# A change to a kernel

A Trainium2 kernel in raw Bass. Each change is traced through the code before it is run; then its result is given, and at the end why.

## The inputs

From the reference program:

~~~python
D_MODEL = 1024
BATCH = 1
SEQ = 512
DEPTH = 2
CHUNK = 64
HEAD_DIM = 64
ROPE_THETA = 10000.0
RMS_EPS = 1e-6
A_Q_HEADS = 8
A_KV_HEADS = 2
A_WINDOW = 128
A_WINDOW_CHUNKS = A_WINDOW // CHUNK
B_HEADS = 4
B_LEFT_CHUNKS = 8
REL_CLIP = 128
C_HEADS = 4
C_BLOCK = 128
D_FF = 2816
CONV_WIDTH = 3
A_Q = A_Q_HEADS * HEAD_DIM
A_KV = A_KV_HEADS * HEAD_DIM
B_HD = B_HEADS * HEAD_DIM
C_HD = C_HEADS * HEAD_DIM
IN_SPLITS = [A_Q, A_KV, A_KV, B_HD, B_HD, B_HD, C_HD, C_HD, C_HD, C_HEADS]
N_IN = sum(IN_SPLITS)
N_BRANCH = 3
kernel_name = "hybrid_gated_swa_chunkrel_fox_convglu"
_drawn_inputs = setup_inputs
def setup_inputs(seed: int = 0) -> dict:
    key = jax.random.key(seed)
    ks = jax.random.split(key, 20)
    f32 = jnp.float32
    def nrm(k, shape, scale):
        return jax.random.normal(k, shape, f32) * scale
    L = DEPTH
    return {
        "x": nrm(ks[0], (BATCH, SEQ, D_MODEL), 1.0),
        "norm1_g": 1.0 + nrm(ks[1], (L, D_MODEL), 0.02),
        "w_in": nrm(ks[2], (L, D_MODEL, N_IN), D_MODEL ** -0.5),
        "b_f": 3.0 + nrm(ks[3], (L, C_HEADS), 0.5),
        "sinks": nrm(ks[4], (L, A_Q_HEADS), 0.5),
        "rel_bias": nrm(ks[5], (L, B_HEADS, 2 * REL_CLIP + 1), 0.1),
        "w_gate": nrm(ks[6], (L, D_MODEL, N_BRANCH * D_MODEL), D_MODEL ** -0.5),
        "b_gate": nrm(ks[7], (L, N_BRANCH * D_MODEL), 0.02),
        "w_br_a": nrm(ks[8], (L, A_Q, D_MODEL), A_Q ** -0.5),
        "w_br_b": nrm(ks[9], (L, B_HD, D_MODEL), B_HD ** -0.5),
        "w_br_c": nrm(ks[10], (L, C_HD, D_MODEL), C_HD ** -0.5),
        "w_out": nrm(ks[11], (L, D_MODEL, D_MODEL), D_MODEL ** -0.5),
        "norm2_g": 1.0 + nrm(ks[12], (L, D_MODEL), 0.02),
        "w_up": nrm(ks[13], (L, D_MODEL, 2 * D_FF), D_MODEL ** -0.5),
        "conv_w": nrm(ks[14], (L, CONV_WIDTH, 2 * D_FF), CONV_WIDTH ** -0.5),
        "conv_b": nrm(ks[15], (L, 2 * D_FF), 0.02),
        "w_down": nrm(ks[16], (L, D_FF, D_MODEL), D_FF ** -0.5),
        "final_g": 1.0 + nrm(ks[17], (D_MODEL,), 0.02),
    }
def setup_inputs(seed=0):
    import zlib
    import numpy as np
    out = dict(_drawn_inputs(seed))
    spreads = {}
    factors = {'norm1_g': 5.404,
     'sinks': 8.0,
     'rel_bias': 6.722,
     'b_gate': 8.0,
     'norm2_g': 2.786,
     'final_g': 2.873}
    for name, (base, spread) in spreads.items():
        noise = np.random.default_rng([zlib.crc32(name.encode()), seed]).standard_normal(out[name].shape)
        drawn = base * np.exp(spread * noise) if base else spread * noise
        out[name] = __import__('jax').numpy.asarray(drawn.astype(out[name].dtype))
    for name, factor in factors.items():
        out[name] = (out[name] * factor).astype(out[name].dtype)
    return out
~~~

## The kernel

This version passes the check below. Parts that the changes do not touch are left out, as marked.

~~~python
from contextlib import ExitStack
import concourse.bass as bass
import numpy as np
from concourse import mybir
F32 = mybir.dt.float32
F32R = mybir.dt.float32r
ACT = mybir.ActivationFunctionType
ALU = mybir.AluOpType
P = 128
L = 2
S = 512
D = 1024
C = D // P
T = S // P
HD = 64
Q_SCALE = HD ** -0.5
EPS = 1e-6
# ... lines 18 to 23 stand in the diff
NEG = -1e30
LOWEST = -3e38
RAW = 4
# ... lines 27 to 39 left out
Q_WIN = {0: 0, 1: 1, 2: 2, 3: 3, 6: 4, 7: 5, 12: 6, 13: 7}
K_WIN = {4: 0, 8: 1, 9: 2, 14: 3, 15: 4}
V_WIN = {5: 0, 10: 1, 11: 2, 16: 3, 17: 4}
# ... lines 43 to 49 stand in the diff
SPLIT_QK = [[("q", p, s, s) for s in range(2)] +
            [("k", max(0, p - 3), s, to) for s in range(2) for to in (s, 1 - s) if p == 0 or p >= A_PAIRS]
            for p in range(PAIRS)]
# ... lines 53 to 56 left out
def steps_per_unit():
    n = [0] * NMIX
    left = NSTEP + 3
    for u in range(NMIX):
        if u < 7:
            want = 0
        elif u < 18:
            want = 3
        elif u < 26:
# ... lines 66 to 74 left out
def groups_of_mixer():
    ahead, inside, g = {}, {}, 0
    for u, unit in enumerate(MIX):
        ahead[u] = []
# ... lines 79 to 87 stand in the diff
        n = 2 if unit[0] == "proj" else 1
        inside[u] = list(range(g, g + n))
        g += n
    return ahead, inside, g
AHEAD, INSIDE, GMIX = groups_of_mixer()
NBANK = 4
assert GMIX % NBANK == 0 and NMIX % SPL == 0 and NUP % RAW == 0 and NDOWN % RAW == 0
def const_array():
    i, j = np.arange(P)[:, None], np.arange(2 * P)[None, :]
# ... lines 97 to 103 stand in the diff
    parts["mask_b"] = np.where(j[:, :P] // chunk <= i // chunk, 0.0, NEG)
    parts["mask_c"] = np.concatenate([np.zeros((P, S - P)), np.where(j[:, :P] <= i, 0.0, NEG)], 1)
    spread = np.zeros((P, 2, 2, P))
    spread1 = np.zeros((P, 2))
    for f in range(4):
        for part in range(2):
            spread[f, 0, part, 32 * f + part] = 1.0
            spread[f, 1, part, 32 * f + 2 + part] = -1.0
            spread1[32 * f + 2 + part, 0] = spread1[32 * f + part, 1] = 1.0
    parts["spread"] = spread.reshape(P, 4 * P)
    parts["spread1"] = spread1
# ... lines 115 to 121 stand in the diff
def rotary_table():
    inv = np.float32(10000.0) ** (-np.arange(0, HD, 2, dtype=np.float32) / np.float32(HD))
    ang = np.arange(S, dtype=np.float32)[None, :] * inv.astype(np.float32)[:, None]
    rows = np.tile(ang, (P // (HD // 2), 1)).astype(np.float64)
    return np.stack([np.cos(rows), np.sin(rows)], 1).astype(np.float32)
# ... lines 127 to 145 left out
class Signal:
    def __init__(self, sem, per_layer, head=0):
        self.sem, self.per_layer, self.head = sem, per_layer, head
    def at(self, layer, n):
        return layer * self.per_layer + (n + 1 + self.head)
def build(nc, A):
    with ExitStack() as ctx:
        def sb(name, shape, dt=F32):
            return ctx.enter_context(nc.sbuf_tensor(name, shape, dt))
        def ps(name):
            return ctx.enter_context(nc.psum_tensor(name, [P, S], F32))
        def sem(name):
            return ctx.enter_context(nc.semaphore(name))
        def signal(name, per_layer, head=0):
            return Signal(sem(name), per_layer, head)
        h = sb("h", [P, C, S])
        hg = sb("hg", [P, 2, C, S], F32R)
        act2 = sb("act2", [P, HALVES[0], 2, S], F32R)
        q = sb("q", [P, C, S])
        k = sb("k", [P, 5, S])
# ... lines 166 to 169 left out
        rt = sb("rt", [P, S])
        tab = sb("tab", [P, 2, S])
        f_rows = sb("f_rows", [P, 2, S], F32R)
        spread = sb("spread", [4, 2, 2, P], F32R)
        rel = sb("rel", [P, 4, S])
        prob = [sb(f"prob{i}", [P, S]) for i in range(3)]
        probT = [sb(f"probT{i}", [P, S]) for i in range(2)]
        tmp = [sb(f"tmp{i}", [P, S]) for i in range(2)]
        consts = sb("consts", [P, CONST_COLS])
# ... lines 179 to 185 stand in the diff
        conv = sb("conv", [P, L * 2 * FF * 4])
        small = sb("small", [P, 3 * C + 9])
# ... lines 188 to 193 left out
        nmx = sb("nmx", [P, 4])
        sums = sb("sums", [P, 4])
# ... lines 196 to 203 stand in the diff
        relr = k[0:8, 2, 0:2 * REL_CLIP + 1]
        sq = probT
# ... lines 206 to 214 left out
        HP = S + 2
        pads = q[:, :, :].rearrange("p c s -> p (c s)")[:, 0:4 * HP].rearrange("p (i s) -> p i s", i=4)
        hpad = [[pads[:, 2 * i + j, :] for j in range(2)] for i in range(2)]
        cv = [[k[:, 2 * i + j, :] for j in range(2)] for i in range(2)]
        th = [v[:, j].rearrange("p t d -> p (t d)") for j in range(2)]
        bank = [ps(f"dense{i}") for i in range(NBANK)]
# ... lines 221 to 228 left out
        rel_in = sem("rel_in")
        rel_out = sem("rel_out")
        ext_ready = sem("ext_ready")
# ... lines 232 to 234 left out
        relrow_in = sem("relrow_in")
        x_turned = sem("x_turned")
# ... lines 237 to 243 stand in the diff
        hg_lo = signal("hg_lo", 2 * C, C)
        sq_done = signal("sq_done", 2 * C, C)
# ... lines 246 to 248 left out
        rt_done = signal("rt_done", 2)
# ... lines 250 to 269 left out
        v_done = signal("v_done", 5)
        aug = signal("aug", 2)
        half_b = signal("half_b", 1)
        rel_m = signal("rel_m", 4)
# ... lines 274 to 292 left out
        pad0 = signal("pad0", 1)
# ... lines 294 to 307 left out
        dsl = bass.ds
        past_wait = {e: sem(f"past_wait_{e}") for e in ("sp", "dve", "pool")}
# ... lines 310 to 312 left out
        def gain(row, m):
            return gains[:, dsl(row * C + m, 1)]
        def cpar(l, chunk, what):
            return conv[:, dsl(l * (2 * FF * 4) + chunk * 4 + what, 1)]
# ... lines 317 to 320 left out
        def raw_value_ffn(l, f, s):
            return 16 * RAW_PER_LAYER[s] * l + (16 * (RAW_AT_FFN[s] + 1) + 4 * (f - s))
# ... lines 323 to 329 stand in the diff
                elif u_[0] == "gate":
                    freed[g_] = (gate_x, u_[1] * C + u_[2])
                elif u_[0] == "proj":
                    e_ = u_[1] * C + 2 * u_[2] + i_
                    freed[g_] = (summed, e_) if u_[1] == 0 else (prod, e_ - C)
                else:
                    freed[g_] = (h_new, u_[1])
# ... lines 337 to 348 left out
        def _(sp):
            x_tiles = A["x"][0].rearrange("(t p) d -> p t d", p=P)
            w_first = A["w_first"].rearrange("l (c p) n -> l p c n", p=P)
            for i in range(4):
                sp.dma_start(x_in[:, :, i * 2 * P:(i + 1) * 2 * P],
                             x_tiles[:, :, i * 2 * P:(i + 1) * 2 * P]).then_inc(x_in_s[i], 16)
                if i == 1:
                    sp.dma_start(raw[:, 0, :].rearrange("p (c n) -> p c n", n=P), w_first[0]).then_inc(raw_in[0], 16)
# ... lines 357 to 368 left out
            def load_mixer(l, n):
                u, s = MIX[n], raw_slot(n)
                wait_alone(sp, "sp", w_lo.sem, w_lo.at(l, n - RAW))
                here = dsl(l, 1)
                if u[0] == "win" and u[1] < A_PAIRS:
                    dst = slot(s, 0, P, P, SLOT)
                    for a in range(2):
                        col = (u[1] + A_PAIRS * a) * HD
                        sp.dma_start(dst[:, :, a * HD:(a + 1) * HD],
                                     one(w_in[here, :, :, col:col + HD])).then_inc(raw_in[s], 16)
                elif u[0] == "win":
                    sp.dma_start(slot(s, 0, P, P, SLOT),
                                 one(w_in[here, :, :, u[1] * P:(u[1] + 1) * P])).then_inc(raw_in[s], 16)
                elif u[0] == "gate":
                    col = u[1] * D + u[2] * P
                    sp.dma_start(slot(s, 0, P, P, SLOT),
                                 one(w_gate[here, :, :, col:col + P])).then_inc(raw_in[s], 16)
                elif u[0] == "proj" and u[1] == 0:
                    for a in range(2):
                        sp.dma_start(slot(s, a * HD, (a + 1) * HD, 2 * P, unit_cols(u)),
                                     w_br[0][here, a, :, :, u[2] * 2 * P:(u[2] + 1) * 2 * P]
                                     .rearrange("l p c n -> p (l c) n")).then_inc(raw_in[s], 16)
                elif u[0] == "proj":
                    sp.dma_start(slot(s, 0, P, 2 * P, unit_cols(u)),
                                 one(w_br[u[1]][here, :, :, u[2] * 2 * P:(u[2] + 1) * 2 * P])).then_inc(raw_in[s], 16)
                else:
                    sp.dma_start(slot(s, 0, P, P, SLOT),
                                 one(w_out[here, :, :, u[1] * P:(u[1] + 1) * P])).then_inc(raw_in[s], 16)
            def load_next_first(l):
                wait_alone(sp, "sp", w_lo.sem, w_lo.at(l, UNITS - RAW))
                sp.dma_start(slot(0, 0, P, P, SLOT), one(w_first[dsl(l + 1, 1)])).then_inc(raw_in[0], 16)
            def load_up(l, f, s, col):
                back = RAW if not isinstance(f, int) or f >= 2 else 2
                wait_alone(sp, "sp", w_lo.sem, w_lo.at(l, NMIX + f - back))
                sp.dma_start(slot(s, 0, P, P, SLOT),
                             one(w_up[dsl(l, 1), :, :, dsl(col, P)])).then_inc(raw_in[s], 16)
# ... lines 405 to 408 left out
            def load_down(l, half):
                part_k = HALVES[half] // 2
                for u, m, part in down_order(half):
                    f = DOWN0[half] + u
                    s = f % RAW
                    wait_alone(sp, "sp", w_lo.sem, w_lo.at(l, NMIX + f - RAW))
                    c0 = PAIR0[half] + part * part_k
                    sp.dma_start(slot(s, 0, P, P, part_k * P),
                                 one(w_down[dsl(l, 1), :, c0:c0 + part_k, m * P:(m + 1) * P])).then_inc(raw_in[s], 16)
            def load_layer_head(l):
                wait_alone(sp, "sp", scores.sem, scores.at(l, -1))
                sp.dma_start(tab[:, :, :], A["rotary"]).then_inc(tab_in, 16)
                wait_alone(sp, "sp", wf_lo_s.sem, wf_lo_s.at(l, -1))
# ... lines 422 to 431 stand in the diff
                        load_mixer(l, n)
                    if n == 0:
                        load_layer_head(l)
                    if n == 3:
                        load_rel(l)
                for half in range(2):
                    for j in range(2):
                        load_up_pair(l, half, j, j)
                    with sp.Fori(1, HALVES[half] // 2) as it:
# ... lines 441 to 444 left out
            for i in range(2 * T):
                sp.wait_ge(o_fin_a if i % 2 else o_fin_v, i // 2 + 1)
                t, half = i // 2, i % 2
                sp.dma_start(A["out"][0, t * P:(t + 1) * P, half * S:(half + 1) * S],
                             out_st[:, t, half * S:(half + 1) * S]).then_inc(stored, 16)
            sp.wait_ge(stored, 2 * T * 16)
        @block.tensor
        def _(pe):
            mm = nc.tensor.matmul
            pe.sem_inc(used.sem, used.head)
            pe.sem_inc(turned.sem, turned.head)
            pe.sem_inc(pv.sem, pv.head)
            pe.sem_inc(scores.sem, scores.head)
            pe.sem_inc(v_turn.sem, v_turn.head)
            pe.wait_ge(ident_in, 16)
            for c in range(C):
# ... lines 461 to 464 left out
                for t in range(T):
                    last = nc.tensor.transpose(bank[c % 4][:, t * P:(t + 1) * P], x_in[:, t, c * P:(c + 1) * P],
                                               ident[:, :])
                last.then_inc(x_turned, 1)
            pe.wait_ge(const_in, 32)
            def split_mm(out, col, s, xhi, xlo, start, stop, m=P):
                a, b = whi[:, s, col:col + m], wlo[:, s, col:col + m]
                mm(out, a, xhi, start=start, stop=False)
                mm(out, a, xlo, start=False, stop=False)
                return mm(out, b, xhi, start=False, stop=stop)
            def bank_free(l, g):
                if g < NBANK:
                    pe.wait_ge(h_new.sem, h_new.at(l, g - NBANK))
                else:
                    sig, e = freed[g - NBANK]
                    pe.wait_ge(sig.sem, sig.at(l, e))
            def mean_squares(l, e):
                pe.wait_ge(ssum_done.sem, ssum_done.at(l, e * C - 1))
                mm(bank_t[:, :], mean, ssum[:, :], start=True, stop=True).then_inc(ms.sem, 1)
            def step_scores(l, i):
# ... lines 485 to 490 left out
                if s == 0 and t == 0:
                    pe.wait_ge(qk_lo.sem, qk_lo.at(l, QK_AT[p + 1] - 1))
                    if forget:
                        pe.wait_ge(aug.sem, aug.at(l, 1))
# ... lines 495 to 504 left out
            def step_turn(l, i):
                pe.wait_ge(s_norm.sem, s_norm.at(l, i))
                pe.wait_ge(p_t.sem, p_t.at(l, i - 1))
                if i == 0:
                    pe.wait_ge(v_done.sem, v_done.at(l, 0))
                for j in range(width(i) // P):
                    last = nc.tensor.transpose(bank_t[:, j * P:(j + 1) * P], prob[i % 3][:, j * P:(j + 1) * P],
                                               ident[:, :])
                last.then_inc(turned.sem, 1)
            def step_pv(l, i):
# ... lines 515 to 519 left out
                if (t, s) == (0, 0):
                    pe.wait_ge(v_done.sem, v_done.at(l, vc))
                nk = width(i) // P
                for j in range(nk):
                    last = mm(bank_y[s * HD:(s + 1) * HD, t * P:(t + 1) * P],
# ... lines 525 to 534 left out
            def turn_v(l, c, out):
                pe.wait_ge(qkv.sem, qkv.at(l, [i for i in V_WIN if V_WIN[i] == c][0]))
                for t in range(T):
                    last = nc.tensor.transpose(out[:, t * P:(t + 1) * P], vt[:, t * P:(t + 1) * P], ident[:, :])
                return last
            def ahead(l, n):
                if n == F_AT:
                    pe.wait_ge(wf_lo_s.sem, wf_lo_s.at(l, 0))
                    pe.wait_ge(rms.sem, rms.at(l, 0))
                    for c in range(C):
                        mm(bank_t[0:4, :], wf_hi[:, c, :], hg[:, 0, c, :], start=c == 0, stop=False)
                        mm(bank_t[0:4, :], wf_hi[:, c, :], hg[:, 1, c, :], start=False, stop=False)
                        last = mm(bank_t[0:4, :], wf_lo[:, c, :], hg[:, 0, c, :], start=False, stop=c == C - 1)
# ... lines 548 to 550 left out
                    turn_v(l, 0, bank_t).then_inc(v_turn.sem, 1)
                for kind, c, g in AHEAD[n]:
                    bank_free(l, g)
# ... lines 554 to 563 stand in the diff
                        mm(bank[g % 4][:, :], spread[:, c, 0, :], f_part[0], start=True, stop=False)
                        mm(bank[g % 4][:, :], spread[:, c, 1, :], f_part[1], start=False, stop=True).then_inc(group.sem, 1)
            def mixer_tiles(u):
# ... lines 567 to 574 left out
            def mixer_unit(l, n):
# ... lines 576 to 580 left out
                for i, (gi, col, xhi, xlo, start, stop) in enumerate(tiles):
# ... lines 582 to 589 left out
                    last = split_mm(bank[INSIDE[n][gi] % 4][:, :], col, s, xhi, xlo, start, stop)
                    if stop:
                        last.then_inc(used.sem if i == len(tiles) - 1 else group.sem, 1)
# ... lines 593 to 596 left out
            def up_unit(l, s, bank_wait, b, first=False):
                sig, e = bank_wait
                pe.wait_ge(sig.sem, sig.at(l, e))
                for c in range(C):
                    if first:
                        pe.wait_ge(hg_lo.sem, hg_lo.at(l, c))
                    last = split_mm(bank[b][:, :], c * P, s, hg[:, 0, c, :], hg[:, 1, c, :], c == 0, c == C - 1)
                last.then_inc(used.sem, 1)
            def up_pair(l, half, j, jj, first):
                f = UP0[half] + 2 * j
                for i in range(2):
                    pe.wait_ge(w_lo.sem, w_lo.at(l, NMIX + f + i))
                    lead = first and half == 0
                    if not isinstance(j, int) or j >= 2:
                        before = (hp, 2 * (PAIR0[half] + j) + i - NBANK)
                    else:
                        before = (h_mid if half else h_new, C - NBANK + 2 * j + i)
# ... lines 614 to 646 left out
            pe.wait_ge(ssum_done.sem, ssum_done.at(L, -1))
            for t in range(T):
                last = mm(bank_t[:, t:t + 1], ssum[:, t * P:(t + 1) * P], mean[:, 0:1], start=True, stop=True)
            last.then_inc(ms.sem, 1)
            for i in range(2 * T):
# ... lines 652 to 656 left out
                for c in range(4):
                    last = nc.tensor.transpose(bank[i % 4][:, c * P:(c + 1) * P],
                                               h[:, 4 * half + c, t * P:(t + 1) * P], ident[:, :])
                last.then_inc(t_fin, 1)
        @block.scalar
        def _(act):
            fn = nc.scalar.activation
            act.sem_inc(p_t.sem, p_t.head)
            act.sem_inc(gate_t.sem, gate_t.head)
# ... lines 666 to 689 left out
            def root(l, e):
                act.wait_ge(ms.sem, ms.at(l, e))
                fn(rt[:, :], bank_t[:, :], ACT.Sqrt, bias=eps).then_inc(rms.sem, 1)
            act.dma_start(ident, A["consts"][:, 0:P]).then_inc(ident_in, 16)
            act.dma_start(gains[:, :], A["gains"]).then_inc(gains_in, 16)
            act.dma_start(relr, A["rel_rev"]).then_inc(rel_in, 16)
            act.dma_start(consts[:, P:], A["consts"][:, P:]).then_inc(const_in, 16)
            act.dma_start(conv[:, :], A["conv"]).then_inc(const_in, 16)
            act.wait_ge(gains_in, 16)
# ... lines 699 to 705 stand in the diff
            def forget_abs(l):
                act.wait_ge(small_in, 16 * l + 16)
# ... lines 708 to 718 left out
            def split_qk_hi(l, item):
                kind, c, s, to = item
                unit = {v: u for u, v in (Q_WIN if kind == "q" else K_WIN).items()}[c]
                act.wait_ge(qkv.sem, qkv.at(l, unit))
                r = slice(s * HD, (s + 1) * HD)
                if kind == "q":
# ... lines 725 to 727 left out
            def step_exp(l, i):
# ... lines 729 to 731 left out
                if p < A_PAIRS:
                    head = p + A_PAIRS * s
                    fn(sink_e[:, r:r + 1], small[:, 3 * C + head:3 * C + head + 1], ACT.Exp, bias=nmx[:, r:r + 1])
# ... lines 735 to 753 left out
            def rotate(l, n):
# ... lines 755 to 759 left out
                for r in range(4):
                    src, sign = (r + 1, -scale) if r % 2 == 0 else (r - 1, scale)
                    last = fn(rot[32 * r:32 * r + 32, :], bank[g % 4][32 * src:32 * src + 32, :], ACT.Copy, scale=sign)
# ... lines 763 to 787 left out
                   bias=cpar(l, i * FF + pair, 3)).then_inc(tap2.sem, 1)
            def up_pair(l, half, j, jj, before):
# ... lines 790 to 795 stand in the diff
                if before:
                    gated(l, half, j - 1, 1 - jj)
            def gated(l, half, j, jj):
# ... lines 799 to 803 left out
                fn(act2[:, dsl(j, 1), 0, :].rearrange("p c s -> p (c s)"), th[jj], ACT.Copy).then_inc(glu_hi.sem, 1)
            with act.Fori(0, L) as l:
                for n in range(NMIX):
# ... lines 807 to 810 left out
                    if n == 0:
                        act.wait_ge(wf_in, 16 * l + 16)
                        fn(wf_hi[:, :, :], wf[:, :, :], ACT.Copy).then_inc(wf_hi_s.sem, 1)
                        root(l, 0)
# ... lines 815 to 828 left out
                        attention_step(l, STEP0[n] + i)
                after(l, NMIX - 1)
# ... lines 831 to 838 stand in the diff
                            up_pair(l, half, it * 2 + jj, jj, True)
                    cols = HALVES[half] // 2 * P
# ... lines 841 to 855 left out
            act.wait_ge(ms.sem, ms.at(L, 0))
            fn(stat[:, 0, :], bank_t[:, 0:T], ACT.Sqrt, bias=eps).then_inc(rms.sem, 1)
            act.wait_ge(rrms_fin, 1)
            for i in range(1, 2 * T, 2):
                act.wait_ge(t_fin, i + 1)
                fn(out_st[:, i // 2, S:2 * S], bank[i % 4][:, :], ACT.Copy, scale=stat[:, 1, i // 2:i // 2 + 1]).then_inc(o_fin_a, 1)
        @block.vector
        def _(dve):
            ve = nc.vector
            dve.sem_inc(w_lo.sem, w_lo.head)
            dve.sem_inc(s_max.sem, s_max.head)
            dve.sem_inc(s_neg.sem, s_neg.head)
            dve.sem_inc(y_lo.sem, y_lo.head)
            dve.sem_inc(wf_lo_s.sem, wf_lo_s.head)
            dve.sem_inc(glu_lo.sem, glu_lo.head)
            def split_lo(l, n, s, r, cols):
# ... lines 872 to 886 stand in the diff
                    ve.scalar_tensor_tensor(out=hg[:, 1, c - 1, :], in0=h[:, c - 1, :], scalar=gain(0, c - 1),
                                            in1=hi_f[:, c - 1, :], op0=ALU.mult, op1=ALU.subtract).then_inc(hg_lo.sem, 1)
# ... lines 889 to 894 stand in the diff
                split_lo(l, NMIX + f, r % SPL, r, cols)
            def norm_lo(l, e, m, row):
# ... lines 897 to 899 left out
            def reciprocal_rms(l, e):
                dve.wait_ge(rms.sem, rms.at(l, e))
                ve.reciprocal(rt[:, :], rt[:, :]).then_inc(rt_done.sem, 1)
            def scale_tables(l):
                dve.wait_ge(rt_done.sem, rt_done.at(l, 0))
# ... lines 905 to 911 left out
            def forget_sum(l):
                dve.wait_ge(f_abs.sem, f_abs.at(l, 0))
                dve.wait_ge(small_in, 16 * l + 16)
                ve.tensor_scalar(f_min[0:4, :], f_lin[0:4, :], small[0:4, 3 * C + 8:3 * C + 9], 0.0,
                                 ALU.add, ALU.min).then_inc(f_mn.sem, 1)
                dve.wait_ge(f_mn.sem, f_mn.at(l, 0))
# ... lines 918 to 923 stand in the diff
            def split_qk_lo(l, n, item):
                kind, c, s, to = item
                r = slice(s * HD, (s + 1) * HD)
                dve.wait_ge(qk_hi.sem, qk_hi.at(l, n))
                if kind == "q":
# ... lines 929 to 934 left out
            def step_max(l, i):
                p, t, s = STEPS[i]
                w, r = width(i), i % 4
                if i == FIRST_B:
                    dve.wait_ge(rel_m.sem, rel_m.at(l, 3))
                if p < A_PAIRS:
                    bias = mask_a[:, 2 * P - w:2 * P]
                elif p < A_PAIRS + B_PAIRS:
                    bias = rel[:, 2 * (p - A_PAIRS) + s, S - w:S]
                else:
                    bias = mask_c[:, S - w:S]
                dve.wait_ge(scores.sem, scores.at(l, i))
                wait_alone(dve, "dve", turned.sem, turned.at(l, i - 3))
                ve.tensor_tensor_reduce(out=prob[i % 3][:, 0:w], in0=bank_s[i % 2][:, 0:w], in1=bias, scale=1.0,
                                        scalar=LOWEST, op0=ALU.add, op1=ALU.max,
                                        accum_out=mx[:, r:r + 1]).then_inc(s_max.sem, 1)
                dve.wait_ge(s_max.sem, s_max.at(l, i))
                if p < A_PAIRS:
                    head = p + A_PAIRS * s
                    if i == 0:
                        dve.wait_ge(small_in, 16 * l + 16)
                    ve.tensor_scalar(nmx[:, r:r + 1], mx[:, r:r + 1], small[:, 3 * C + head:3 * C + head + 1], -1.0,
# ... lines 957 to 959 left out
            def step_norm(l, i):
# ... lines 961 to 963 left out
                if p < A_PAIRS:
                    ve.tensor_tensor(sums[:, r:r + 1], sums[:, r:r + 1], sink_e[:, r:r + 1], ALU.add).then_inc(s_tot.sem, 1)
# ... lines 966 to 974 left out
            def attention_step(l, i):
# ... lines 976 to 981 left out
                for item in qk_items(i - 1):
                    p = (i - 1) // (2 * T) + 1
                    split_qk_lo(l, QK_AT[p] + SPLIT_QK[p].index(item), item)
            def ahead(l, n):
                if n == F_AT:
                    forget_x(l)
                if V_AT.get(n) == 0:
                    dve.wait_ge(v_turn.sem, v_turn.at(l, 0))
                    ve.tensor_copy(v[:, 0].rearrange("p t d -> p (t d)"), bank_t[:, :]).then_inc(v_done.sem, 1)
                for kind, c, g in AHEAD[n]:
# ... lines 992 to 1003 stand in the diff
                u, g = MIX[n], INSIDE[n][0]
                b = bank[g % 4]
# ... lines 1006 to 1009 left out
                if u[0] == "win":
                    i = u[1]
                    if i in ROPE:
# ... lines 1013 to 1020 left out
                        ve.tensor_tensor(dst, dst, rot[:, :], ALU.add).then_inc(qkv.sem, 1)
                    elif i in Q_WIN:
                        ve.scalar_tensor_tensor(out=q[:, Q_WIN[i], :], in0=b[:, :], scalar=Q_SCALE, in1=rt[:, :],
                                                op0=ALU.mult, op1=ALU.mult).then_inc(qkv.sem, 1)
                    elif i in K_WIN:
# ... lines 1026 to 1029 left out
                elif u[0] == "gate":
                    ve.tensor_tensor(tmp[u[2] % 2][:, :], b[:, :], rt[:, :], ALU.mult).then_inc(gate_x.sem, 1)
                elif u[0] == "proj":
                    for i in range(2):
                        m = 2 * u[2] + i
                        e = u[1] * C + m
# ... lines 1036 to 1042 stand in the diff
                        if u[1] == 0:
                            ve.scalar_tensor_tensor(out=acc[m], in0=t[:, :], scalar=1.0, in1=bi[:, :],
                                                    op0=ALU.add, op1=ALU.mult).then_inc(summed.sem, 1)
                        else:
                            ve.scalar_tensor_tensor(out=t[:, :], in0=t[:, :], scalar=1.0, in1=bi[:, :],
                                                    op0=ALU.add, op1=ALU.mult).then_inc(prod.sem, 1)
                            dve.wait_ge(prod.sem, prod.at(l, e - C))
                            ve.tensor_tensor(acc[m], acc[m], t[:, :], ALU.add).then_inc(summed.sem, 1)
# ... lines 1051 to 1056 left out
                else:
                    m = u[1]
                    ve.tensor_tensor(h[:, m, :], h[:, m, :], b[:, :], ALU.add).then_inc(h_new.sem, 1)
                    if m == C - 1:
                        norm_lo(l, m, m, 2 * l + 1)
            def hp_evac(l, half, i, j, jj):
                dve.wait_ge(used.sem, used.at(l, NMIX + UP0[half] + 2 * j + i))
                ve.tensor_tensor(hpad[i][jj][:, 2:HP], bank[2 * jj + i][:, :], rt[:, :], ALU.mult).then_inc(hp.sem, 1)
            def taps(l, half, i, j, jj):
# ... lines 1066 to 1068 left out
                ve.scalar_tensor_tensor(out=cv[i][jj], in0=hpad[i][jj][:, 1:HP - 1], scalar=cpar(l, i * FF + pair, 1),
                                        in1=cv[i][jj], op0=ALU.mult, op1=ALU.add).then_inc(tap1.sem, 1)
                dve.wait_ge(tap1.sem, tap1.at(l, e))
                ve.scalar_tensor_tensor(out=cv[i][jj], in0=hpad[i][jj][:, 0:S], scalar=cpar(l, i * FF + pair, 0),
                                        in1=cv[i][jj], op0=ALU.mult, op1=ALU.add).then_inc(tap0.sem, 1)
            def gated(l, half, j, jj):
# ... lines 1075 to 1077 left out
                ve.scalar_tensor_tensor(out=th[jj], in0=th[jj], scalar=1.0, in1=cv[0][jj],
                                        op0=ALU.add, op1=ALU.mult).then_inc(silu.sem, 1)
# ... lines 1080 to 1083 left out
            def gated_lo(l, half, j, jj):
                pair = PAIR0[half] + j
                dve.wait_ge(glu_hi.sem, glu_hi.at(l, pair))
                to = act2[:, dsl(j, 1), :, :].rearrange("p c i s -> p (c i) s")
                ve.tensor_tensor(to[:, 1, :], th[jj], to[:, 0, :].bitcast(F32), ALU.subtract).then_inc(glu_lo.sem, 1)
            def down_evac(l, half, u, m):
# ... lines 1090 to 1092 left out
                ve.tensor_tensor(h[:, m, :], h[:, m, :], bank[m % NBANK][:, :],
                                 ALU.add).then_inc(h_new.sem if half else h_mid.sem, 1)
            def up_pair(l, half, j, jj, before, before2):
                f = UP0[half] + 2 * j
                if not (half == 0 and isinstance(j, int) and j == 0):
# ... lines 1098 to 1103 stand in the diff
                elif half == 1:
                    down_evac(l, 0, 2 * C - 1, C - 1)
# ... lines 1106 to 1117 stand in the diff
            dve.wait_ge(const_in, 32)
            with dve.Fori(0, L) as l:
                for n in range(NMIX):
# ... lines 1121 to 1124 left out
                    if n == 0:
# ... lines 1126 to 1128 left out
                        reciprocal_rms(l, 0)
# ... lines 1130 to 1133 left out
                        forget_sum(l)
                    if n == F_AT + 4:
# ... lines 1136 to 1141 stand in the diff
                        attention_step(l, STEP0[n] + i)
                    if n == QK_UNIT:
# ... lines 1144 to 1147 left out
                    if n + 1 < NMIX:
                        ahead(l, n + 1)
                for half in range(2):
# ... lines 1151 to 1157 left out
                    for u, m, part in down_order(half):
                        f = DOWN0[half] + u
                        split_lo_ffn(l, f, f % RAW, HALVES[half] // 2 * P)
                        if u == 0:
                            gated_lo(l, half, last - 1, 0)
                            taps(l, half, 0, last, 1)
                            hp_evac(l, half, 1, last, 1)
# ... lines 1165 to 1175 left out
            for c in range(C):
                dve.wait_ge(sq_done.sem, sq_done.at(L, c - C))
                ve.tensor_scalar(h[:, c, :], h[:, c, :], gain(2 * L, c), None, ALU.mult).then_inc(y_fin, 1)
            dve.wait_ge(rms.sem, rms.at(L, 0))
            ve.reciprocal(stat[:, 1, :], stat[:, 0, :]).then_inc(rrms_fin, 1)
            dve.wait_ge(rrms_fin, 1)
            for i in range(0, 2 * T, 2):
                dve.wait_ge(t_fin, i + 1)
                ve.tensor_scalar(out_st[:, i // 2, 0:S], bank[i % 4][:, :], stat[:, 1, i // 2:i // 2 + 1], None,
                                 ALU.mult).then_inc(o_fin_v, 1)
        @block.gpsimd
        def _(pool):
            def add_square(m, ready, own):
                if m == 0:
                    wait_alone(pool, "pool", sq_done.sem, ready)
                    nc.gpsimd.tensor_copy(ssum[:, :], sq[0][:, :]).then_inc(ssum_done.sem, 1)
                else:
                    pool.wait_ge(sq_done.sem, ready)
# ... lines 1194 to 1206 stand in the diff
                        add_square(m, sq_done.at(l, e * C + m), ssum_done.at(l, e * C + m - 1))
def kernel(**inputs):
    import concourse.bacc as bacc
    from concourse.bass_utils import run_bass_kernel_spmd
    a = {name: np.ascontiguousarray(x) for name, x in inputs.items()}
    def chunks(x):
        x = x.reshape(*x.shape[:-1], -1, P)
        return np.moveaxis(x, -1, 0)
    norms = np.stack([a["norm1_g"], a["norm2_g"]], 1).reshape(2 * L, D)
    small = np.zeros((L, P, 3 * C + 9), np.float32)
    small[:, :, 0:3 * C] = np.moveaxis(chunks(a["b_gate"]), 0, 1)
    small[:, :, 3 * C:3 * C + 8] = a["sinks"][:, None, :]
    small[:, 0:4, 3 * C + 8] = a["b_f"]
    conv = np.concatenate([a["conv_w"], a["conv_b"][:, None, :]], 1)
    conv = np.moveaxis(chunks(conv), 2, 3).reshape(P, -1)
    first = np.concatenate([a["w_in"][:, :, h * HD:(h + 1) * HD] for h in (0, A_PAIRS)], 2)
    arrays = {
        "x": a["x"], "w_in": a["w_in"], "w_first": np.concatenate([first, first[:1]], 0), "w_gate": a["w_gate"], "w_br_a": a["w_br_a"], "w_br_b": a["w_br_b"],
        "w_br_c": a["w_br_c"], "w_out": a["w_out"], "w_up": a["w_up"], "w_down": a["w_down"],
        "gains": chunks(np.concatenate([norms, a["final_g"][None]], 0)).reshape(P, -1),
        "conv": conv, "small": small,
        "rel_rev": a["rel_bias"][:, :, ::-1].reshape(L * 4, 2 * REL_CLIP + 1),
# ... lines 1229 to 1232 left out
    for name, x in arrays.items():
        arrays[name] = np.ascontiguousarray(x)
        aps[name] = nc.dram_tensor(f"in_{name}", x.shape, F32, kind="ExternalInput").ap()
    aps["out"] = nc.dram_tensor("out_0", (1, S, D), F32, kind="ExternalOutput").ap()
# ... lines 1237 to 1239 left out
~~~

## The check

Each version is built for the chip and then run in the instruction-level simulator with its race detector on. The run must end, and the outputs must be finite and agree with the reference within bounds. A version can fail by a data race, a semaphore race, a deadlock, NaN or inf, wrong values, a read of memory that it has not written, or a refusal by the build. The simulator fills memory that was never written with NaN and refuses most reads of bytes that still belong to an earlier tile.

## Change 1, to the kernel above

~~~diff
--- before.py
+++ after.py
@@ -18,6 +18,7 @@
 A_PAIRS, B_PAIRS, C_PAIRS = 4, 2, 2
 PAIRS = A_PAIRS + B_PAIRS + C_PAIRS
 REL_CLIP = 128
+EXT = P + S
 D_FF = 2816
 FF = D_FF // P
 HALVES = (12, 10)
@@ -43,7 +44,7 @@
 ROPE = [0, 1, 2, 3, 4]
 V_AT = {7: 0, 12: 1, 13: 2, 18: 3, 19: 4}
 AUG_AT = 15
-REL_AT = [8, 9, 10, 11]
+REL_AT = 10
 F_AT = 2
 STEPS = [(p, t, s) for p in range(PAIRS) for t in range(T) for s in range(2)]
 NSTEP = len(STEPS)
@@ -79,9 +80,6 @@
         if V_AT.get(u, 0) > 0:
             ahead[u].append(("v", V_AT[u], g))
             g += 1
-        if u in REL_AT:
-            ahead[u].append(("rel", REL_AT.index(u), g))
-            g += 1
         if u == AUG_AT:
             ahead[u] += [("aug", 0, g), ("aug", 1, g + 1)]
             g += 2
@@ -97,7 +95,6 @@
     chunk = S // 8
     parts = {}
     parts["ident"] = np.eye(P)
-    parts["flip"] = np.eye(P)[::-1]
     parts["mean"] = np.full((P, P), 1.0 / D)
     age = (i // chunk + 2) - j // chunk
     parts["mask_a"] = np.where((age == 0) | (age == 1), 0.0, NEG)
@@ -115,7 +112,7 @@
     parts["eps"] = np.full((P, 1), EPS)
     return np.concatenate([parts[n] for n in CONST_AT], 1).astype(np.float32)
 CONST_AT, CONST_COLS = {}, 0
-for _name, _n in (("ident", P), ("flip", P), ("mean", P), ("mask_a", 2 * P), ("mask_b", P), ("mask_c", S), ("spread", 4 * P),
+for _name, _n in (("ident", P), ("mean", P), ("mask_a", 2 * P), ("mask_b", P), ("mask_c", S), ("spread", 4 * P),
                   ("spread1", 2), ("eps", 1)):
     CONST_AT[_name] = (CONST_COLS, _n)
     CONST_COLS += _n
@@ -179,7 +176,7 @@
         def const(name):
             at, n = CONST_AT[name]
             return consts[:, at:at + n]
-        ident, flip, mean = const("ident"), const("flip"), const("mean")
+        ident, mean = const("ident"), const("mean")
         mask_a, mask_b, mask_c = const("mask_a"), const("mask_b"), const("mask_c")
         spread1, eps = const("spread1"), const("eps")
         gains = sb("gains", [P, (2 * L + 1) * C])
@@ -196,8 +193,7 @@
         sink_e = sb("sink_e", [P, 4])
         rsum = sb("rsum", [P, 4])
         hi_f = hg[:, 0].bitcast(F32)
-        rel_ext = nc.dram_tensor("rel_ext", [L * 4, 640], F32, kind="Internal").ap()
-        rel_rows = nc.dram_tensor("rel_rows", [L, 4, P, S], F32, kind="Internal").ap()
+        rel_ext = nc.dram_tensor("rel_ext", [L * 4, P, EXT], F32, kind="Internal").ap()
         x_in = q[:, :, :].rearrange("p c s -> p (c s)").rearrange("p (t d) -> p t d", t=T)
         out_st = x_in
         ext = k[0:8, 0:2, :].rearrange("p c s -> p (c s)")
@@ -237,7 +233,7 @@
         w_hi = signal("w_hi", UNITS)
         w_lo = signal("w_lo", UNITS, RAW)
         used = signal("used", UNITS, SPL)
-        group = signal("group", 2 + 4 + 12)
+        group = signal("group", 2 + 12)
         h_mid = signal("h_mid", C)
         h_new = signal("h_new", 2 * C, C)
         hg_hi = signal("hg_hi", 2 * C, C)
@@ -323,7 +319,7 @@
         freed = {}
         for n_, u_ in enumerate(MIX):
             for kind_, c_, g_ in AHEAD[n_]:
-                freed[g_] = ({"v": v_done, "aug": aug, "rel": rel_m}[kind_], c_)
+                freed[g_] = ({"v": v_done, "aug": aug}[kind_], c_)
             for i_, g_ in enumerate(INSIDE[n_]):
                 if u_[0] == "win":
                     freed[g_] = (rope_cos, u_[1]) if u_[1] in ROPE else (qkv, u_[1])
@@ -422,10 +418,14 @@
                 sp.dma_start(wf[:, :, :], one(w_in[dsl(l, 1), :, :, 18 * P:18 * P + 4])).then_inc(wf_in, 16)
                 wait_alone(sp, "sp", gate_t.sem, gate_t.at(l, -1))
                 sp.dma_start(small[:, :], A["small"][dsl(l, 1), :, :].rearrange("l p n -> p (l n)")).then_inc(small_in, 16)
+            def shifted(l, i):
+                head = rel_ext[dsl(l * 4 + i, 1), :, :].rearrange("h q s -> h (q s)")[:, P - 1:P - 1 + P * (EXT - 1)]
+                return head.rearrange("h (q s) -> (h q) s", s=EXT - 1)[:, 0:S]
             def load_rel(l):
                 wait_alone(sp, "sp", s_neg.sem, s_neg.at(l, -1))
-                sp.wait_ge(rel_out, 16 * (1 + L * 4))
-                sp.dma_start(rel[:, :, :], rel_rows[dsl(l, 1), :, :, :].rearrange("l h p s -> p (l h) s")).then_inc(relrow_in, 16)
+                sp.wait_ge(rel_out, 16)
+                for i in range(4):
+                    sp.dma_start(rel[:, i, :], shifted(l, i)).then_inc(relrow_in, 16)
             with sp.Fori(0, L) as l:
                 for n in range(NMIX):
                     if n > 0:
@@ -554,10 +554,6 @@
                     if kind == "v":
                         last = turn_v(l, c, bank[g % 4])
                         last.then_inc(v_turn.sem, 1)
-                    elif kind == "rel":
-                        if c == 0:
-                            pe.wait_ge(relrow_in, 16 * l + 16)
-                        mm(bank[g % 4][:, :], flip, rel[:, c, :], start=True, stop=True).then_inc(group.sem, 1)
                     else:
                         pe.wait_ge(spread_r, 1)
                         pe.wait_ge(f_lo.sem, f_lo.at(l, 0))
@@ -699,7 +695,7 @@
             for c in range(C):
                 gained_hi(c, 0, c + 1)
                 square(c, c + 1, c - 1 if c >= 2 else None)
-                if c == 3:
+                if c == 1:
                     split_hi(0, 0, 0, 0, 16, SLOT)
             act.wait_ge(const_in, 32)
             fn(spread[:, :, :, :].rearrange("p c i n -> p (c i n)"), const("spread")[0:4, :], ACT.Copy).then_inc(spread_r, 1)
@@ -790,6 +786,8 @@
                 f, pair = UP0[half] + 2 * j, PAIR0[half] + j
                 if not (half == 0 and isinstance(j, int) and j == 0):
                     split_hi_ffn(l, f, 2 * jj, SLOT)
+                if half == 0 and isinstance(j, int) and j == 1:
+                    root(l, 1)
                 if before:
                     conv_tap2(l, 0, 1 - jj, pair - 1)
                 split_hi_ffn(l, f + 1, 2 * jj + 1, SLOT)
@@ -831,8 +829,6 @@
                 for half in range(2):
                     last = HALVES[half] - 1
                     up_pair(l, half, 0, 0, False)
-                    if half == 0:
-                        root(l, 1)
                     up_pair(l, half, 1, 1, True)
                     with act.Fori(1, HALVES[half] // 2) as it:
                         for jj in range(2):
@@ -872,15 +868,11 @@
                 dve.wait_ge(w_hi.sem, w_hi.at(l, n))
                 ve.tensor_tensor(wlo[:, s, 0:cols], raw[:, r, 0:cols], whi[:, s, 0:cols].bitcast(F32),
                                  ALU.subtract).then_inc(w_lo.sem, 1)
-            dve.wait_ge(rel_in, 16)
-            ve.tensor_copy(ext[:, 0:383], relr[:, 0:1].to_broadcast([8, 383]))
-            ve.memset(ext[:, 639:640], 0.0)
-            ve.tensor_copy(ext[:, 383:639], relr[:, 0:2 * REL_CLIP]).then_inc(ext_ready, 1)
             dve.wait_ge(gains_in, 16)
             for c in range(C):
                 dve.wait_ge(x_turned, c + 1)
                 ve.tensor_copy(h[:, c, :], bank[c % 4][:, :]).then_inc(h_new.sem, 1)
-                if c == 5:
+                if c == 3:
                     split_lo(0, 0, 0, 0, SLOT)
                 if c > 0:
                     dve.wait_ge(hg_hi.sem, c)
@@ -889,6 +881,10 @@
             dve.wait_ge(hg_hi.sem, C)
             ve.scalar_tensor_tensor(out=hg[:, 1, C - 1, :], in0=h[:, C - 1, :], scalar=gain(0, C - 1),
                                     in1=hi_f[:, C - 1, :], op0=ALU.mult, op1=ALU.subtract).then_inc(hg_lo.sem, 1)
+            dve.wait_ge(rel_in, 16)
+            ve.tensor_copy(ext[:, 0:383], relr[:, 0:1].to_broadcast([8, 383]))
+            ve.memset(ext[:, 639:EXT], 0.0)
+            ve.tensor_copy(ext[:, 383:639], relr[:, 0:2 * REL_CLIP]).then_inc(ext_ready, 1)
             def split_lo_mixer(l, n):
                 split_lo(l, n, n % SPL, raw_slot(n), unit_cols(MIX[n]))
             def split_lo_ffn(l, f, r, cols):
@@ -918,6 +914,10 @@
                 dve.wait_ge(f_log.sem, f_log.at(l, 0))
                 ve.tensor_tensor_scan(f_cum[0:4, :], f_min[0:4, :], f_aux[0:4, :], 0.0,
                                       ALU.add, ALU.subtract).then_inc(f_sum.sem, 1)
+            def mask_rel(l):
+                dve.wait_ge(relrow_in, 64 * l + 64)
+                for i in range(4):
+                    ve.tensor_tensor(rel[:, i, S - P:S], rel[:, i, S - P:S], mask_b, ALU.add).then_inc(rel_m.sem, 1)
             def forget_lo(l):
                 dve.wait_ge(f_hi.sem, f_hi.at(l, 0))
                 ve.tensor_tensor(f_part[1], f_cum[0:4, :], f_part[0].bitcast(F32), ALU.subtract).then_inc(f_lo.sem, 1)
@@ -992,12 +992,8 @@
                     if kind == "v":
                         dve.wait_ge(v_turn.sem, v_turn.at(l, c))
                         ve.tensor_copy(v[:, c].rearrange("p t d -> p (t d)"), bank[g % 4][:, :]).then_inc(v_done.sem, 1)
-                    elif kind == "rel":
+                    else:
                         dve.wait_ge(group.sem, group.at(l, c))
-                        ve.tensor_copy(rel[:, c, 0:S - P], bank[g % 4][:, 0:S - P])
-                        ve.tensor_tensor(rel[:, c, S - P:S], bank[g % 4][:, S - P:S], mask_b, ALU.add).then_inc(rel_m.sem, 1)
-                    else:
-                        dve.wait_ge(group.sem, group.at(l, 4 + c))
                         ve.tensor_scalar(f_rows[:, c, :], bank[g % 4][:, :], spread1[:, c:c + 1], None,
                                          ALU.add).then_inc(aug.sem, 1)
             def after(l, n):
@@ -1036,7 +1032,7 @@
                         bi = bank[INSIDE[n][i] % 4]
                         t = tmp[m % 2]
                         if i == 0:
-                            dve.wait_ge(group.sem, group.at(l, 6 + e // 2))
+                            dve.wait_ge(group.sem, group.at(l, 2 + e // 2))
                         else:
                             dve.wait_ge(used.sem, used.at(l, n))
                         dve.wait_ge(gate_t.sem, gate_t.at(l, e))
@@ -1098,6 +1094,12 @@
                     split_lo_ffn(l, f, 2 * jj, SLOT)
                 if before2:
                     gated_lo(l, half, j - 2, jj)
+                elif before and half == 0:
+                    reciprocal_rms(l, 1)
+                    ve.memset(pads[:, :, 0:2], 0.0).then_inc(pad0.sem, 1)
+                    dve.wait_ge(pad0.sem, pad0.at(l, 0))
+                    dve.wait_ge(rt_done.sem, rt_done.at(l, 1))
+                    hp_evac(l, half, 0, 0, 0)
                 if before:
                     taps(l, half, 0, j - 1, 1 - jj)
                     hp_evac(l, half, 1, j - 1, 1 - jj)
@@ -1106,12 +1108,8 @@
                 split_lo_ffn(l, f + 1, 2 * jj + 1, SLOT)
                 if before:
                     gated(l, half, j - 1, 1 - jj)
-                elif half == 0:
-                    reciprocal_rms(l, 1)
-                    ve.memset(pads[:, :, 0:2], 0.0).then_inc(pad0.sem, 1)
-                    dve.wait_ge(pad0.sem, pad0.at(l, 0))
-                    dve.wait_ge(rt_done.sem, rt_done.at(l, 1))
-                hp_evac(l, half, 0, j, jj)
+                if before or half == 1:
+                    hp_evac(l, half, 0, j, jj)
             def halve_gate_bias(l):
                 dve.wait_ge(small_in, 16 * l + 16)
                 ve.tensor_scalar(gate_b[:, :], small[:, 0:3 * C], 0.5, None, ALU.mult).then_inc(half_b.sem, 1)
@@ -1136,6 +1134,8 @@
                         forget_lo(l)
                     if n - 1 in ROPE:
                         after(l, n - 1)
+                    if n == REL_AT:
+                        mask_rel(l)
                     if n == 9:
                         halve_gate_bias(l)
                     for i in range(N_STEPS[n]):
@@ -1194,13 +1194,10 @@
                     pool.wait_ge(ssum_done.sem, own)
                     nc.gpsimd.tensor_tensor(ssum[:, :], ssum[:, :], sq[m % 2][:, :], ALU.add).then_inc(ssum_done.sem, 1)
             pool.wait_ge(ext_ready, 1)
-            pool.dma_start(rel_ext[:, :], ext[:, 0:640]).then_inc(rel_out, 16)
+            copies = ext[:, 0:EXT].rearrange("h (o s) -> h o s", o=1).to_broadcast([L * 4, P, EXT])
+            pool.dma_start(rel_ext[:, :, :], copies).then_inc(rel_out, 16)
             for m in range(C):
                 add_square(m, m + 1, m)
-            pool.wait_ge(rel_out, 16)
-            for i in range(L * 4):
-                shifted = bass.AP(tensor=rel_ext.tensor, offset=i * 640, ap=[[1, P], [1, S]])
-                pool.dma_start(rel_rows[i // 4, i % 4], shifted).then_inc(rel_out, 16)
             with pool.Fori(0, L) as l:
                 for e in range(2):
                     for m in range(C):
~~~

### Trace

1. The hunks, in order.
- `EXT = P + S` = 640.
- `REL_AT` becomes the integer 10. The four "rel" groups leave `AHEAD`, and `flip` leaves the constants.
- `rel_ext` becomes DRAM [8, 128, 640]; `rel_rows` goes.
- `group` has 2 + 12 per layer; `freed` loses "rel".
- SP: `shifted` and four DMAs into `rel[:, i, :]`, with `rel_out` awaited at 16.
- PE: the flip matmul and its `relrow_in` wait go.
- ACT: the prologue `split_hi` moves from c == 3 to c == 1; `root(l, 1)` moves into `up_pair` j = 1.
- DVE: the `ext` block moves from before the prologue loop to after it; prologue `split_lo` moves from c == 5 to c == 3; `mask_rel` is added at n == 10; `group` indices become c and 2 + e // 2; the second-norm block moves into j = 1.
- Pool: one broadcast DMA to `rel_ext`; the eight shifted copies and `pool.wait_ge(rel_out, 16)` go.

2. Index of the shifted read. Head i flattens to 81920 elements, and the slice is 127 to 127 + 128·639 = 81919, in bounds. Split with s = 639, row q starts at 127 + 639q = 640q + (127 − q). So rel[q, s] = ext[127 − q + s]. Formerly row p held ext[p + s] and `flip` sent row 127 − m to m, giving ext[127 − m + s]. These are the same values. Row 127 ends at 127 + 127·639 + 511 = 81791. Columns 0..638 are used, all filled by the copies (0..382, 383..638). The `(h q)` merge has h of count 1, the same form as `"l p c n -> p (l c) n"` elsewhere.

3. Broadcast DMA. The source is `ext[:, 0:EXT]` with a zero-step middle dim of 128; the destination names each of 8·128·640 elements once. The Trainium skill's DMA page allows a repeating source and forbids only a repeating destination. It makes 1024 runs of 2560 bytes, no cast. Legal on what is printed.

4. Who orders the new DRAM read? Pool's DMA adds 16 to `rel_out` on completion, and SP has `sp.wait_ge(rel_out, 16)` before `shifted`. One DMA feeds that semaphore, so 16 means all landed. Whether the first write of `k[:, 0, :]` waits for this DMA's read of `ext` stands in left-out lines; nothing is inferred from it.

5. `relrow_in`: four DMAs of 16 give 64 per layer. `dve.wait_ge(relrow_in, 64 * l + 64)` takes the full count for l = 0 (64) and l = 1 (128). Layer 1's DMAs start only after `s_neg.at(1, -1)`, which comes after `mask_rel(0)` on DVE. `rel` columns 0..383 come from the DMA, 384..511 get `mask_b` added, and four `rel_m` increments match `rel_m.at(l, 3)` at FIRST_B. That step is number 32 (four A pairs of eight), far past the few steps run by n = 10.

6. `group` counts. Without "rel", the signalled groups are two aug (0, 1) and twelve first halves of proj (e // 2 = 0..11, indices 2..13). Total 14, equal to 2 + 12. Four groups removed leave GMIX a multiple of 4. These agree.

7. The moved `ext` block, with its neighbours. New DVE order: for c = 0..7 wait `x_turned`, copy h, and for c > 0 wait `hg_hi` ≥ c; then `dve.wait_ge(hg_hi.sem, C)`; only then the `ext` copies and `.then_inc(ext_ready, 1)`. So `ext_ready` now needs `hg_hi` = 8. Who waits on `ext_ready`? Pool, as its first instruction: `pool.wait_ge(ext_ready, 1)`, ahead of `for m in range(C): add_square(m, m + 1, m)`. That order is unchanged. Does ACT need Pool in order to bring `hg_hi` to 8?

8. ACT prologue: `gained_hi(c, 0, c + 1)` then `square(c, c + 1, c - 1 if c >= 2 else None)`. The body of `square` is left out, but its third argument begins at c = 2 with value 1 and grows by one. `sq = probT` has two buffers, and Pool reads `sq[m % 2]`. Square 2 overwrites `sq[0]`, which `add_square(0)` must have read; that add raises `ssum_done` to 1 = c − 1. At c = 3 the value 2 is the count after `add_square(1)`, which frees `sq[1]`. Pool's own third argument `own` = m confirms that the counting starts at 0. `ssum_done` is incremented only in `add_square`, so this argument is the buffer-free wait on `ssum_done`.

9. Run by hand.
- ACT c = 0: `hg_hi` = 1, square 0 into `sq[0]`.
- ACT c = 1: `hg_hi` = 2, square 1 into `sq[1]`, then `split_hi` on raw slot 0, fed by SP.
- ACT c = 2: `hg_hi` = 3, then square 2 waits for `ssum_done` ≥ 1.
- Pool: still at `ext_ready` ≥ 1, so `add_square(0)` has not run and `ssum_done` = 0.
- DVE: c = 0..2 pass; c = 3 copies h, does `split_lo` (its `w_hi` comes from ACT's c = 1), passes `hg_hi` ≥ 3; c = 4 copies h and stops at `hg_hi` ≥ 4.
- `hg_hi` ≥ 4 needs ACT's c = 3, which is behind square 2 on the same in-order queue.
The cycle is DVE (`hg_hi` 4) → ACT (`ssum_done` 1) → Pool (`ext_ready` 1) → DVE. No timing breaks it.

10. Could another line release it? `ext_ready` has one printed increment, at the moved block. In the version before, that block stood ahead of the loop and waited only for `rel_in`, raised by an ACT DMA before the ACT loop, so Pool was freed early. If `square` had no such wait, `sq[0]` would be overwritten unread, as Pool has no other signal to ACT; a pass would not follow from that either.

11. The earlier splits: ACT's `split_hi` at c = 1 precedes DVE's `split_lo` at c = 3, so no new cycle arises there.

12. Second norm, half 0. ACT j = 1: `split_hi_ffn`, `root(l, 1)`, `conv_tap2`. DVE j = 1: `split_lo_ffn`, `reciprocal_rms`, pads memset, both waits, `hp_evac` of j = 0, then `taps`. Evacuation order stays (0,0), (1,0), (0,1). ACT's root waits on `ms` from PE, whose issue point in the pair is left out. No fault shows in the printed lines.

13. Weighing. Index, count and DRAM order of the rel path hold. The fault is in the prologue: `ext_ready` moved behind `hg_hi` = 8 while Pool still waits for it before the adds that free `sq`. It is met before the layer loop on every schedule. The forecast is a hang in the prologue, with ACT, DVE and Pool each waiting on the next.

Verdict before the run: it deadlocks (chance of passing: 4 in 100).

### Result

The version deadlocked.

~~~text
DeadlockException: Deadlock detected!
simulate(): machine quiescent with 30 timeline(s) still parked — deadlock:
  core 0 I-10408: parked on SemWait { wait: SyncWait { sync_type: semaphore, id: 113, ant_name: Some("ext_ready"), wait_mode: sem_ge_imm, wait_value: Some(1), wait_reg: None }, receive_overhead_ns: 8 }
  core 0 I-10549: parked on SemWait { wait: SyncWait { sync_type: semaphore, id: 112, ant_name: Some("rel_out"), wait_mode: sem_ge_imm, wait_value: Some(16), wait_reg: None }, receive_overhead_ns: 0 }
  core 0 I-1315: parked on SemWait { wait: SyncWait { sync_type: semaphore, id: 126, ant_name: Some("hg_lo"), wait_mode: sem_ge_reg, wait_value: None, wait_reg: Some("PE_tmp_1312") }, receive_overhead_ns: 29 }
  core 0 I-5387: parked on SemWait { wait: SyncWait { sync_type: semaphore, id: 128, ant_name: Some("ssum_done"), wait_mode: sem_ge_imm, wait_value: Some(1), wait_reg: None }, receive_overhead_ns: 8 }
[cut]
~~~

## Trying a fix

Step 9 found this cycle: Pool's `ext_ready` ≥ 1 (I-10408) and `ssum_done` ≥ 1 (I-5387) are two of the message's four printed waits; the rest is cut. Pool must add the squares before awaiting `ext`; its wait moves, so DVE's new order stays.

~~~diff
--- before.py
+++ after.py
@@ -1194,9 +1194,9 @@
                     pool.wait_ge(ssum_done.sem, own)
                     nc.gpsimd.tensor_tensor(ssum[:, :], ssum[:, :], sq[m % 2][:, :], ALU.add).then_inc(ssum_done.sem, 1)
+            for m in range(C):
+                add_square(m, m + 1, m)
             pool.wait_ge(ext_ready, 1)
             copies = ext[:, 0:EXT].rearrange("h (o s) -> h o s", o=1).to_broadcast([L * 4, P, EXT])
             pool.dma_start(rel_ext[:, :, :], copies).then_inc(rel_out, 16)
-            for m in range(C):
-                add_square(m, m + 1, m)
             with pool.Fori(0, L) as l:
                 for e in range(2):
~~~

The eight adds need only ACT's squares, so `hg_hi` reaches 8, DVE raises `ext_ready`, and Pool's DMA brings `rel_out` to 16 for SP. No count changes. The DMA now reads `ext` later, so the first write of `k[:, 0, :]` depends on a guard likely in left-out lines. The moved second norm, which the hang kept from running, is the other risk. A pass is likelier than not. Chance of passing: 79 in 100.

The patched version passed the check.

The run confirms that adds ahead of Pool's wait clear the hang; it was not run on a chip. The patch cures the fault and gives up starting Pool's DMA ahead of those adds. Moving the `ext` block ahead of DVE's loop would also mend it, undoing that move. The message prints two more waits, `rel_out` and `hg_lo`, which stand behind the cycle; DVE's wait on `hg_hi`, which closes it, is not printed. The guard on `k` was a guess at left-out lines.

## Why change 1 failed

The rule, from the code: a wait can be met only if its increment does not, directly or through other engines, sit behind the work queued after that wait. Before the change the `ext` block stood ahead of DVE's loop, behind `rel_in` alone, so Pool's first wait needed none of Pool's own adds.

A chip would hang too: the waits are unsatisfiable at any timing, and the Trainium skill's page on debugging hangs names unsatisfiable semaphore waits as a cause.

The trace in hindsight. Step 9 decided it, and the steps that lead to it, 7 and 8, hold. Step 8 inferred the wait inside `square`, whose body is left out, from its third argument; the parked `ssum_done` with value 1 bears that out.

The patched version keeps the broadcast to `rel_ext`, `shifted`, the count of 64, the group counts and the second norm as the change wrote them, so its pass supports steps 2 to 6 and step 12, though no run tested them singly. It moves Pool's read of `ext` behind the adds and leaves DVE's write in place. Step 4's open question of `ext` against later writes of `k` is therefore answered only for that version, and the guard itself is not shown.

To carry over. When a block that raises a semaphore moves later in one engine's stream, list every wait it now stands behind, and check whether the engine that waits on it has, queued behind its own wait, work on which those waits depend, here through a third engine's buffer reuse.
